# A change to a kernel

A Trainium2 kernel in raw Bass. Each change is traced through the code before it is run; then its result is given, and at the end why.

## The inputs

From the reference program:

~~~python
D_MODEL = 1024
BATCH = 1
SEQ = 512
DEPTH = 2
N_HEADS = 16
HEAD_DIM = D_MODEL // N_HEADS
D_FF = -(-8 * D_MODEL // (3 * 256)) * 256
N_A_LAYERS = DEPTH // 2
N_B_LAYERS = DEPTH - N_A_LAYERS
BLOCK = 128
ROPE_THETA = 10000.0
NORM_EPS = 1e-6
DILATED_BRANCHES = ((128, 1), (512, 4), (2048, 16))
DEPTH_2 = 1
CHUNK = 64
D_SHORT = D_MODEL
D_CONF = D_MODEL
SHORT_K = 3
CONF_K = 31
D_FF_2 = -(-8 * D_MODEL // (3 * 256)) * 256
N_MOD = 6
EPS = 1e-6
LN_EPS = 1e-5
SPLITS = (D_SHORT, 2 * D_SHORT, 3 * D_SHORT,
          3 * D_SHORT + D_CONF, 3 * D_SHORT + 2 * D_CONF,
          3 * D_SHORT + 2 * D_CONF + D_MODEL)
D_IN = 3 * D_SHORT + 2 * D_CONF + 2 * D_MODEL
_drawn_inputs = setup_inputs
def setup_inputs(seed=0):
    out = dict(first_inputs(seed))
    for name, value in second_inputs(seed + 1).items():
        if name != "x":
            out[name + "_2"] = value
    return out
def setup_inputs(seed=0):
    import zlib
    import numpy as np
    out = dict(_drawn_inputs(seed))
    spreads = {}
    factors = {'norm_mix': 3.285,
     'norm_kv': 8.0,
     'norm_ffn': 2.92,
     'norm_final': 2.728,
     'norm_mix_g_2': 3.016,
     'conv_conf_b_2': 27.103,
     'conf_ln_g_2': 51.937,
     'conf_ln_b_2': 183.037,
     'norm_ffn_g_2': 3.701}
    for name, (base, spread) in spreads.items():
        noise = np.random.default_rng([zlib.crc32(name.encode()), seed]).standard_normal(out[name].shape)
        drawn = base * np.exp(spread * noise) if base else spread * noise
        out[name] = __import__('jax').numpy.asarray(drawn.astype(out[name].dtype))
    for name, factor in factors.items():
        out[name] = (out[name] * factor).astype(out[name].dtype)
    return out
~~~

## The kernel

This version passes the check below. Parts that the changes do not touch are left out, as marked.

~~~python
from contextlib import ExitStack
import numpy as np
import concourse.bass as bass
from concourse import mybir
F32 = mybir.dt.float32
F32R = mybir.dt.float32r
BF16 = mybir.dt.bfloat16
ALU = mybir.AluOpType
ACT = mybir.ActivationFunctionType
P = 128
SEQ = 512
D = 1024
KD = D // P
HEADS = 16
HD = 64
# ... lines 16 to 20 left out
CONF_K = 31
EPS = 1e-6
LN_EPS = 1e-5
BLK = 128
NB = SEQ // BLK
# ... lines 26 to 29 left out
U_CONF, U_SHORT, U_GA, U_GB, U_CO, U_OUT = 100, 108, 120, 128, 132, 136
U_END = U_FFN[2] + (2 * FT + len(PARTS) * KD) // 2
CHUNKS = ((0, 384), (384, 768), (768, 1280))
OFF_K = {3: 0, 2: 128, 1: 384, 0: 768}
OFF_Q = {0: 0, 1: 128, 2: 384, 3: 768}
TRI = 1280
C_ID, C_ONE, C_NTRI, C_NONE, C_MASK, C_PERM, C_COS, C_SIN, C_COUNT = 0, 128, 256, 384, 512, 640, 768, 1280, 1792
C_ALL = C_COUNT + TRI
V_MIX0, V_MIX1, V_KV, V_FFN0, V_FFN1, V_FIN, V_MIX2, V_CB, V_LG, V_LB, V_FFN2, V_FIN2, V_C, V_ADA = (
    0, 8, 16, 24, 32, 40, 48, 56, 64, 72, 80, 88, 96, 104)
V_SW = V_ADA + 48
# ... lines 41 to 48 stand in the diff
    i, j = np.arange(P)[:, None], np.arange(P)[None, :]
    t[:, C_ID:C_ID + P] = i == j
    t[:, C_ONE:C_ONE + P] = 1.0
# ... lines 52 to 54 left out
    half = HD // 2
    for m in range(P):
        head, r = divmod(m, HD)
        if r < half:
# ... lines 59 to 74 left out
def wait(eng, sem, value):
    if isinstance(value, int) and value <= 0:
        return
    eng.wait_ge(sem, value)
def wait_apart(eng, sem, value, passed):
    eng.wait_ge(sem, value)
    if not isinstance(value, int):
        eng.sem_inc(passed, 1)
def loop(eng, lo, hi, body, peel=False):
    if peel:
        body(lo)
        lo += 1
    with eng.Fori(lo, hi) as i:
        body(i)
def build_program(nc, x_t, const_d, vec_d, stream, ada_w, out_t):
    with ExitStack() as ctx:
        def sb(name, shape, dt=F32, stack=ctx):
            return stack.enter_context(nc.sbuf_tensor(name, shape, dt))
        def sem(name):
            return ctx.enter_context(nc.semaphore(name))
        h = sb("h", [P, KD, SEQ])
        xh, xl = sb("xh", [P, KD, SEQ], F32R), sb("xl", [P, KD, SEQ], F32R)
        yh, yl = sb("yh", [P, KD, SEQ], F32R), sb("yl", [P, KD, SEQ], F32R)
# ... lines 98 to 104 left out
        rstd = sb("rstd", [P, SEQ])
        ssum = sb("ssum", [P, SEQ])
        sq = [sb(f"sq{s}", [P, SEQ]) for s in range(2)]
        tmp = [sb(f"tmp{s}", [P, SEQ]) for s in range(2)]
        modc = sb("modc", [P, 48])
        cs = sb("cs", [P, KD])
        small = sb("small", [P, 16])
# ... lines 112 to 116 left out
        with ExitStack() as r:
            ma, sgb = sb("ma", [P, KD, SEQ], F32, r), sb("sgb", [P, KD, SEQ], F32, r)
        x2h, x2l = sb("x2h", [P, KD, SEQ], F32R), sb("x2l", [P, KD, SEQ], F32R)
        with ExitStack() as r:
# ... lines 121 to 126 left out
            ez, sp = sb("ez", [P, TRI], F32, r), sb("sp", [P, TRI], F32, r)
# ... lines 128 to 132 left out
        PADC = CONF_K - 1
        PADS = SHORT_K - 1
        cin = sb("cin", [P, KD, PADC + SEQ])
        acc = sb("acc", [P, KD, SEQ])
        csb, sgt = sb("csb", [P, SEQ]), sb("sgt", [P, SEQ])
        cv = sb("cv", [P, PADS + SEQ])
        G = [ctx.enter_context(nc.psum_tensor(f"G{s}", [P, SEQ], F32)) for s in range(2)]
        Z = [ctx.enter_context(nc.psum_tensor(f"Z{s}", [P, SEQ], F32)) for s in range(3)]
        O = ctx.enter_context(nc.psum_tensor("O", [P, SEQ], F32))
        T = ctx.enter_context(nc.psum_tensor("T", [P, SEQ], F32))
        M = ctx.enter_context(nc.psum_tensor("M", [P, SEQ], F32))
        in_h, in_vec, in_con = sem("in_h"), sem("in_vec"), sem("in_con")
        landed = [sem("landed0"), sem("landed1")]
        w_hi, w_lo = sem("w_hi"), sem("w_lo")
        used = sem("used")
        evac = [sem("evac0"), sem("evac1")]
        consts = sem("consts")
        cs_ready = sem("cs_ready")
# ... lines 151 to 157 left out
        x_hi, x_lo = sem("x_hi"), sem("x_lo")
# ... lines 159 to 164 left out
        v_tr, v_nat = sem("v_tr"), sem("v_nat")
        perm, rot = sem("perm"), sem("rot")
# ... lines 167 to 173 stand in the diff
        ada_fold, ada_sum, ada_mm = sem("ada_fold"), sem("ada_sum"), sem("ada_mm")
        modc_ready, gmc_ready, y_ready = sem("modc_ready"), sem("gmc_ready"), sem("y_ready")
        padded = sem("padded")
        tap_d, tap_p = sem("tap_d"), sem("tap_p")
        u_ready, u_added = sem("u_ready"), sem("u_added")
        s_tap = sem("s_tap")
        s_hi, s_lo = sem("s_hi"), sem("s_lo")
        mean_ready, centred, ln_t, ln_s, u_hi, u_lo = [
            sem(n) for n in ("mean_ready", "centred", "ln_t", "ln_s", "u_hi", "u_lo")]
        mix_t, mix_hi, mix_lo = sem("mix_t"), sem("mix_hi"), sem("mix_lo")
        done, stored = sem("done"), sem("stored")
        passed = sem("passed")
# ... lines 186 to 188 left out
        def tile(buf, n):
            return buf[:, n, :] if isinstance(n, int) else buf[:, bass.ds(n, 1), :].rearrange("p a s -> p (a s)")
        def col(buf, n):
            return buf[:, n:n + 1] if isinstance(n, int) else buf[:, bass.ds(n, 1)]
        ident = con[:, C_ID:C_ID + P]
        ones = con[:, C_ONE:C_ONE + P]
        Q_IN, Q_FFN0, Q_MID, Q_FFN1, Q_FIN, Q_MIX2, Q_VAR, Q_FFN2, Q_OUT = range(9)
        S_IN, S_FFN0, S_MID, S_FFN1, S_FIN, S_MIX2, S_MEAN, S_VAR, S_FFN2, S_OUT = range(10)
        @block.sync
        def _(eng):
            def load(u, s):
                wait(eng, w_lo, 2 * (u - 1) + s + 1)
# ... lines 201 to 209 stand in the diff
            for which in range(2):
                u = U_FFN[which]
                for part, nt in enumerate(PARTS):
                    with eng.Fori(at, u + nt) as v:
                        load(v, 0)
                        load(v, 1)
                    u += nt
                    idx = 12 * which + 4 * part - u
                    def with_ada(v):
                        for s in range(2):
                            load(v, s)
                            j = 2 * (v + idx) + s
                            wait(eng, ada_sum, j - 1)
                            src = ada_w[j] if isinstance(j, int) else ada_w[bass.ds(j, 1)].rearrange("a p k c -> (a p) k c")
                            eng.dma_start(araw[s][:, :, :], src).then_inc(ada_land[s], 16)
                    loop(eng, u, u + KD // 2, with_ada, peel=which + part == 0)
                    u += KD // 2
                    at = u
# ... lines 228 to 235 left out
        def _(eng):
            def split_hi(u, s):
                if isinstance(u, int) and u >= U_END:
                    return
                wait(eng, landed[s], 16 * (u + 1))
                wait(eng, used, 2 * (u - 1) + s + 1)
                eng.activation(wh[s][:, :, :], raw[s][:, :, :], ACT.Copy).then_inc(w_hi, 1)
            def square(n, s, count, src, ready, value):
                wait_apart(eng, ready, value, passed)
                if not isinstance(count, int) or count > 1:
                    wait_apart(eng, sq_added, count - 1, passed)
                eng.activation(sq[s][:, :], tile(src, n), ACT.Square).then_inc(sq_ready, 1)
# ... lines 248 to 361 left out
            def ffn(which, hid, last):
                u, f = U_FFN[which], FT * which
                for part, nt in enumerate(PARTS):
                    with eng.Fori(u, u + nt) as v:
# ... lines 366 to 373 left out
                        else:
# ... lines 375 to 378 left out
                            wait_apart(eng, evac[1], v + 1, passed)
                            eng.activation(tile(hid, n), csb[:, :], ACT.Copy).then_inc(a_hi, 1)
                    u, f = u + nt, f + nt
                    if part < len(PARTS) - 1:
                        with eng.Fori(u, u + KD // 2) as v:
                            split_hi(v + 1, 0)
                            split_hi(v + 1, 1)
# ... lines 386 to 388 left out
            def modulated(shift, dst, before):
                with eng.Fori(0, KD // 2) as i:
                    for s in range(2):
                        n = 2 * i + s
                        wait_apart(eng, mod_t, n + before + 1, passed)
                        eng.activation(tile(dst, n), tmp[s][:, :], ACT.Identity,
# ... lines 395 to 407 stand in the diff
            ffn(0, yh, lambda u: residual(u, Q_MID, V_MIX1, V_KV))
            eng.preload_act_table_set("natural_log_exp_and_others")
            attention(1)
            residual(U_WO[1], Q_FFN1, V_FFN1)
            ffn(1, yh, lambda u: residual(u, Q_FIN))
            for n in range(KD):
                square(n, n % 2, 8 * Q_MIX2 + n, h, y_ready, n + 1)
# ... lines 415 to 424 stand in the diff
                        g = 3 * par + j
                        return U_SHORT + 3 * i + g // 2, g % 2
                    u, s = step(0)
                    split_hi(u + 1, s)
                    eng.wait_ge(used, 2 * u + s + 1)
                    up, sp_ = step(-2)
                    eng.wait_ge(evac[sp_], up + 1)
                    eng.activation(csb[:, :], G[s][:, :], ACT.Copy).then_inc(evac[s], 1)
                    for j in (1, 2):
                        u, s = step(j)
                        split_hi(u + 1, s)
                    wait_apart(eng, evac[s], u + 1, passed)
                    eng.activation(tile(yh, 2 * i + par), sq[0][:, :], ACT.Copy).then_inc(s_hi, 1)
            with eng.Fori(U_GA, U_GA + KD) as u:
                split_hi(u + 1, 0)
                eng.wait_ge(used, 2 * u + 1)
# ... lines 441 to 453 stand in the diff
                               bias=vec[:, V_LB + n:V_LB + n + 1]).then_inc(ln_s, 1)
                eng.wait_ge(ln_s, n + 1)
                eng.activation(yh[:, n, :], acc[:, n, :], ACT.Copy).then_inc(u_hi, 1)
            with eng.Fori(U_CO, U_CO + KD // 2) as u:
                for s in range(2):
                    n = 2 * (u - U_CO) + s
                    split_hi(u + 1, s)
                    wait_apart(eng, mix_t, n + 1, passed)
                    eng.activation(tile(xh, n), tmp[s][:, :], ACT.Copy).then_inc(mix_hi, 1)
# ... lines 463 to 466 left out
        def _(eng):
            def split_lo(u, s):
                if isinstance(u, int) and u >= U_END:
                    return
                eng.wait_ge(w_hi, 2 * u + s + 1)
                eng.tensor_tensor(wl[s][:, :, :], raw[s][:, :, :], f32(wh[s][:, :, :]), ALU.subtract).then_inc(w_lo, 1)
# ... lines 473 to 506 left out
            def attention(layer):
                base = PAIRS * layer
                def slot(i, par, gemm=True, attn=True):
# ... lines 510 to 514 left out
                    def project(j):
                        u, s = step(j)
                        eng.wait_ge(used, 2 * u + s + 1)
                        if j < 2:
                            wait(eng, qk_lo, 2 * gp)
                        else:
                            wait(eng, v_tr, gp)
                        if j == 0:
                            eng.scalar_tensor_tensor(qkv[j][:, :], G[s][:, :], HD ** -0.5, rstd[:, :], ALU.mult,
                                                     ALU.mult).then_inc(evac[s], 1)
                        else:
                            eng.tensor_tensor(qkv[j][:, :], G[s][:, :], rstd[:, :], ALU.mult).then_inc(evac[s], 1)
                        split_lo(u + 1, s)
                    def scores_a(hh):
                        n = 3 * (2 * a + hh)
                        for c, (lo, hi) in enumerate(CHUNKS):
                            eng.wait_ge(z_ln, n + c + 1)
                            eng.scalar_tensor_tensor(sp[:, lo:hi], Z[c][:, 0:hi - lo], 0.0, ez[:, lo:hi], ALU.max,
                                                     ALU.add).then_inc(sp_ready, 1)
# ... lines 534 to 536 left out
                    def maxima_b(hh):
                        n = 2 * a + hh
                        for b in range(NB):
# ... lines 540 to 542 left out
                            wait_apart(eng, z_done, 3 * (2 * (gp - 1) + hh) + c + 1, passed)
                            eng.tensor_tensor_reduce(sp[:, o:o + w], Z[c][:, z0:z0 + w],
                                                     con[:, C_COUNT + o:C_COUNT + o + w], 1.0, -3e38, ALU.add,
                                                     ALU.max, small[:, b:b + 1]).then_inc(zmax, 1)
                        eng.wait_ge(zmax, NB * n + NB)
                        eng.tensor_scalar(small[:, 4:8], small[:, 0:4], -1.0, None, ALU.mult).then_inc(zneg, 1)
                    def inverse_b(hh):
# ... lines 550 to 555 stand in the diff
                        eng.tensor_copy(sp[:, lo:hi], Z[1][:, 0:hi - lo]).then_inc(p_cp_d, 1)
                    def rotate(j):
                        eng.wait_ge(perm, 2 * p + j + 1)
                        eng.tensor_tensor(tmp[j][:, :], T[:, :], con[:, C_SIN:C_SIN + SEQ], ALU.mult).then_inc(rot, 1)
                    def out_lo():
                        eng.wait_ge(o_hi, gp)
                        eng.tensor_tensor(tile(yl, a), O[:, :], f32(tile(yh, a)), ALU.subtract).then_inc(o_lo, 1)
# ... lines 563 to 626 left out
            def modulated(gm, shift, hi, lo, before, x_before):
                with eng.Fori(0, KD // 2) as i:
                    for s in range(2):
                        n = 2 * i + s
                        eng.wait_ge(x_lo, n + x_before - 1)
                        eng.scalar_tensor_tensor(tmp[s][:, :], tile(h, n), col(gmc, gm + n), rstd[:, :], ALU.mult,
                                                 ALU.mult).then_inc(mod_t, 1)
                    for s in range(2):
                        n = 2 * i + s
                        eng.wait_ge(x_hi, n + x_before + 1)
# ... lines 637 to 665 stand in the diff
            statistic(S_IN, EPS)
            eng.wait_ge(rstd_ready, 1)
            attention(0)
            residual(U_WO[0], x_before=KD, gains=V_FFN0)
            statistic(S_FFN0, EPS)
            eng.wait_ge(rstd_ready, 2)
            ffn(0, lambda u: residual(u, x_before=2 * KD, gains=V_MIX1, x2_before=0, gains2=V_KV))
# ... lines 673 to 680 left out
            eng.tensor_tensor(modc[:, :], M[:, 0:48], vec[:, V_ADA:V_ADA + 48], ALU.add).then_inc(modc_ready, 1)
            eng.wait_ge(modc_ready, 1)
            for at, scale, gain in ((0, M_SC1, V_MIX2), (KD, M_SC2, V_FFN2)):
                eng.scalar_tensor_tensor(gmc[:, at:at + KD], modc[:, scale:scale + KD], 1.0, vec[:, gain:gain + KD],
                                         ALU.add, ALU.mult).then_inc(gmc_ready, 1)
            statistic(S_FIN, EPS)
            eng.wait_ge(rstd_ready, 5)
            for n in range(KD):
                eng.scalar_tensor_tensor(h[:, n, :], h[:, n, :], vec[:, V_FIN + n:V_FIN + n + 1], rstd[:, :],
                                         ALU.mult, ALU.mult).then_inc(y_ready, 1)
            statistic(S_MIX2, EPS)
            eng.wait_ge(rstd_ready, 6)
            eng.wait_ge(gmc_ready, 2)
# ... lines 694 to 707 stand in the diff
                        g = 3 * par + j
# ... lines 709 to 715 stand in the diff
                    eng.wait_ge(used, 2 * u + s + 1)
                    wait(eng, s_lo, n)
# ... lines 718 to 724 stand in the diff
                            eng.wait_ge(evac[sv], uv + 1)
                            eng.tensor_scalar(sq[1][:, :], cv[:, 0:SEQ], weight, None, ALU.mult).then_inc(s_tap, 1)
                        else:
                            eng.wait_ge(s_tap, SHORT_K * n + k)
                            eng.scalar_tensor_tensor(sq[1][:, :], cv[:, k:k + SEQ], weight, sq[1][:, :], ALU.mult,
                                                     ALU.add).then_inc(s_tap, 1)
                    u, s = step(2)
                    eng.wait_ge(s_tap, SHORT_K * n + SHORT_K)
# ... lines 733 to 769 stand in the diff
                eng.tensor_tensor(acc[:, n, :], acc[:, n, :], rstd[:, :], ALU.mult).then_inc(ln_t, 1)
                if n >= 2:
# ... lines 772 to 774 left out
            eng.wait_ge(evac[1], U_GB)
            def mix(u):
                for s in range(2):
                    n = 2 * (u - U_CO) + s
                    wait(eng, mix_lo, n - 1)
                    eng.wait_ge(used, 2 * u + s + 1)
                    eng.tensor_tensor(tmp[s][:, :], G[s][:, :], tile(sgb, n), ALU.mult).then_inc(evac[s], 1)
                    split_lo(u + 1, s)
                    eng.wait_ge(evac[s], u + 1)
                    eng.tensor_tensor(tmp[s][:, :], tmp[s][:, :], tile(ma, n), ALU.add).then_inc(mix_t, 1)
                    eng.wait_ge(mix_hi, n + 1)
                    eng.tensor_tensor(tile(xl, n), tmp[s][:, :], f32(tile(xh, n)), ALU.subtract).then_inc(mix_lo, 1)
# ... lines 787 to 798 left out
        def _(eng):
# ... lines 800 to 815 left out
            def attention(layer):
                base = PAIRS * layer
                def slot(i, par, gemm=True, attn=True):
                    p = 2 * i + par
                    a, gp = p - 1, p + base
                    def lo(dst_h, dst_l, j):
                        eng.wait_ge(qk_hi, 2 * gp + j + 1)
                        eng.tensor_tensor(dst_l[par][:, :], qkv[j][:, :], f32(dst_h[par][:, :]),
                                          ALU.subtract).then_inc(qk_lo, 1)
                    def scores_a(hh):
# ... lines 826 to 837 stand in the diff
                                          ALU.mult).then_inc(roped_c, 1)
                        eng.wait_ge(roped_c, 2 * p + j + 1)
                        eng.tensor_tensor(qkv[j][:, :], qkv[j][:, :], tmp[j][:, :], ALU.add).then_inc(roped, 1)
                    if layer == 0:
                        if attn:
                            scores_a(0)
                        if gemm:
                            lo(qh, ql, 0)
                        if attn:
                            scores_a(1)
# ... lines 848 to 861 stand in the diff
                with eng.Fori(0, PAIRS // 2 - 1) as i:
                    slot(i, 1)
                    slot(i + 1, 0)
                slot(PAIRS // 2 - 1, 1)
                slot(PAIRS // 2, 0, gemm=False)
            def fold_ada(which, part, rnd=None):
                def pair(idx):
                    for s in range(2):
                        j = 2 * idx + s
                        eng.wait_ge(ada_land[s], 16 * (idx + 1))
                        wait(eng, ada_sum, j)
                        eng.tensor_tensor(aprod[:, :, :], araw[s][:, :, :],
                                          cs[:, :].unsqueeze(2).to_broadcast([P, KD, P]), ALU.mult).then_inc(ada_fold, 1)
                        for m, half in enumerate((4, 2)):
                            eng.wait_ge(ada_fold, 3 * j + m + 1)
                            eng.tensor_tensor(aprod[:, 0:half, :], aprod[:, 0:half, :], aprod[:, half:2 * half, :],
                                              ALU.add).then_inc(ada_fold, 1)
# ... lines 879 to 886 left out
            def ffn(which, hid_h, hid_l, rnd):
                f = FT * which
                for part, nt in enumerate(PARTS):
                    def hidden(m):
                        n = m - f
                        if which < 2:
# ... lines 893 to 895 left out
                            wait(eng, a_lo, m)
                            eng.tensor_tensor(af[:, :], si[:, :], us[:, :], ALU.mult).then_inc(a_raw, 1)
                            eng.wait_ge(a_hi, m + 1)
                            eng.tensor_tensor(tile(hid_l, n), af[:, :], f32(tile(hid_h, n)), ALU.subtract)\
                               .then_inc(a_lo, 1)
                        else:
                            eng.wait_ge(a_hi, m + 1)
                            eng.tensor_tensor(tile(hid_l, n), csb[:, :], f32(tile(hid_h, n)), ALU.subtract)\
                               .then_inc(a_lo, 1)
                    loop(eng, f, f + nt, hidden, peel=f == 0)
                    f += nt
                    if which < 2:
# ... lines 908 to 915 stand in the diff
                    if m == 0:
                        wait(eng, u_ready, t)
                        eng.tensor_tensor(tmp[0][:, :], src, weight, ALU.mult).then_inc(tap_p, 1)
                    else:
                        before = NP_OPS * t + 2 * m - 1
                        eng.wait_ge(tap_p, before)
                        eng.tensor_tensor(tmp[1][:, :], src, weight, ALU.mult).then_inc(tap_p, 1)
                        eng.wait_ge(tap_p, before + 1)
                        eng.tensor_tensor(tmp[0][:, :], tmp[0][:, :], tmp[1][:, :], ALU.add).then_inc(tap_p, 1)
            def add_u(t):
                eng.wait_ge(u_ready, t + 1)
                wait(eng, u_added, t)
                eng.tensor_tensor(ssum[:, :], ssum[:, :], tile(acc, t), ALU.add).then_inc(u_added, 1)
# ... lines 929 to 937 left out
            ffn(0, yh, yl, Q_MID)
# ... lines 939 to 942 left out
            ffn(1, yh, yl, Q_FIN)
            inverse_root(S_FIN, 6)
            eng.memset(cin[:, :, 0:PADC], 0.0).then_inc(padded, 1)
            eng.memset(cv[:, 0:PADS], 0.0).then_inc(padded, 1)
# ... lines 947 to 956 stand in the diff
            clear(8)
            add_round(Q_VAR)
# ... lines 959 to 961 left out
            ffn(2, xh, xl, Q_OUT)
            inverse_root(S_OUT, 11)
        @block.tensor
        def _(eng):
            def product(u, s, src_h, src_l, ready, before, kt=KD, ks=None):
                for k in (range(kt) if ks is None else ks):
                    if k == 0:
                        eng.wait_ge(w_lo, 2 * u + s + 1)
                        wait(eng, evac[s], u)
                    eng.wait_ge(ready, before + k + 1)
                    eng.matmul(G[s][:, :], wh[s][:, k, :], src_h[:, k, :], start=k == 0, stop=False)
                    eng.matmul(G[s][:, :], wh[s][:, k, :], src_l[:, k, :], start=False, stop=False)
                    mm = eng.matmul(G[s][:, :], wl[s][:, k, :], src_h[:, k, :], start=False, stop=k == kt - 1)
                    if k == kt - 1:
                        mm.then_inc(used, 1)
            def steps(u0, pairs, src_h, src_l, ready, before, kt=KD):
                with eng.Fori(u0, u0 + pairs) as u:
                    for s in range(2):
                        product(u, s, src_h, src_l, ready, before, kt)
            def statistic(ready, count):
                eng.wait_ge(ready, count)
                for b in range(NB):
                    mm = eng.matmul(O[:, b:b + 1], ssum[:, BLK * b:BLK * b + BLK], ones[:, 0:1], start=True, stop=True)
# ... lines 985 to 988 left out
            def attention(layer):
                base = PAIRS * layer
                x_before = 2 * KD * layer
                def slot(i, par, gemm=True, attn=True):
# ... lines 993 to 997 left out
                    def project(lo, hi):
                        if not gemm:
                            return
                        for j in range(3):
                            ks = range(max(lo - 8 * j, 0), min(hi - 8 * j, 8))
                            u, s = step(j)
                            if len(ks) == 0:
                                continue
                            if layer == 1 and j > 0:
                                product(u, s, x2h, x2l, x2_lo, 0, ks=ks)
                            else:
                                product(u, s, xh, xl, x_lo, x_before, ks=ks)
                    def scores(hh):
# ... lines 1011 to 1013 left out
                        for c in range(3):
                            strips = {0: (3, 2), 1: (1,), 2: (0,)}[c] if layer == 0 else {0: (0, 1), 1: (2,), 2: (3,)}[c]
                            for m, b in enumerate(strips):
# ... lines 1017 to 1029 left out
                                for x, y in ((0, 0), (0, 1), (1, 0)):
                                    mm = eng.matmul(out, st[x][rows, blk], mv[y][rows, cols],
                                                    start=(m == 0 and x == 0 and y == 0), stop=False,
                                                    skip_group_check=True)
                                if layer == 0:
                                    mm = eng.matmul(out[:, 0:BLK], idb[:, :], maskb[:, :], start=False, stop=False,
                                                    skip_group_check=True)
                            mm.then_inc(z_done, 1)
                    def cumulate(hh):
                        n = 3 * (2 * a + hh)
                        for c, strips in enumerate(((3, 2), (1,), (0,))):
                            eng.wait_ge(sp_lo, n + c + 1)
                            for b in strips:
                                o = OFF_K[b] - CHUNKS[c][0]
                                for later in range(b, NB):
                                    w = SEQ - BLK * later
                                    at = o + BLK * (later - b)
                                    for part in (sph, spl):
                                        mm = eng.matmul(Z[c][:, at:at + w], (ntri if later == b else nones)[:, :],
                                                        part[:, OFF_K[later]:OFF_K[later] + w], start=False,
# ... lines 1050 to 1062 stand in the diff
                        n = 2 * a + hh
                        if hh == 0:
                            eng.wait_ge(v_nat, gp)
                        for b in (3, 2, 1, 0):
# ... lines 1067 to 1073 left out
                            src = (wa if layer == 0 else sp)[:, OFF_K[b]:OFF_K[b] + w]
                            mm = eng.matmul(O[rows, BLK * b:SEQ], vn[ap][:, b, rows], src, start=b == 3, stop=b == 0,
                                            skip_group_check=True)
                        mm.then_inc(pv_done, 1)
                    def values():
# ... lines 1079 to 1082 left out
                        for b in range(NB):
                            mm = eng.transpose(T[:, BLK * b:BLK * b + BLK], qkv[2][:, BLK * b:BLK * b + BLK], ident)
                        mm.then_inc(v_tr, 1)
                    def swap(j):
                        u, s = step(j)
                        eng.wait_ge(evac[s], u + 1)
                        if j == 0:
                            wait(eng, v_nat, gp)
# ... lines 1091 to 1094 left out
                    if layer == 0:
                        if attn:
                            scores(0)
# ... lines 1098 to 1116 stand in the diff
                        project(0, 4)
                        if attn:
                            scores(0)
                            values()
                        project(4, 8)
                        if not attn:
                            statistic(sq_added, KD * (Q_MID + 1))
                        project(8, 10)
# ... lines 1125 to 1143 left out
                with eng.Fori(0, PAIRS // 2 - 1) as i:
# ... lines 1145 to 1147 left out
                slot(PAIRS // 2, 0, gemm=False)
            def ffn(which, src_h, src_l, hid_h, hid_l, x_before, stat_idx=None, count=None):
                u, f = U_FFN[which], FT * which
                for part, nt in enumerate(PARTS):
# ... lines 1152 to 1160 stand in the diff
                    u += nt
                    with eng.Fori(u, u + KD // 2) as v:
                        for s in range(2):
                            product(v, s, hid_h, hid_l, a_lo, f, nt)
                            if which < 2:
                                j = 2 * (v + (12 * which + 4 * part - u)) + s
# ... lines 1167 to 1170 left out
            eng.wait_ge(in_con, 16)
            eng.wait_ge(consts, 4)
            attention(0)
            steps(U_WO[0], 4, yh, yl, o_lo, 0)
            ffn(0, xh, xl, yh, yl, KD, S_FFN0, KD * (Q_FFN0 + 1))
            attention(1)
            steps(U_WO[1], 4, yh, yl, o_lo, PAIRS)
            ffn(1, xh, xl, yh, yl, 3 * KD, S_FFN1, KD * (Q_FFN1 + 1))
            statistic(sq_added, KD * (Q_FIN + 1))
            spread_root(S_FIN)
# ... lines 1181 to 1194 stand in the diff
            spread_root(S_FFN2)
            ffn(2, yh, yl, xh, xl, 5 * KD)
            statistic(sq_added, KD * (Q_OUT + 1))
            spread_root(S_OUT)
def tiles(w):
    k, n = w.shape
    return w.reshape(k // P, P, n // P, P).transpose(2, 1, 0, 3)
def ffn_tiles(gate, up, down):
    g, u, at = tiles(gate), tiles(up), 0
# ... lines 1204 to 1213 left out
def kernel(**inp):
# ... lines 1215 to 1217 left out
    turn = lambda *ts: np.stack(ts, 1).reshape(-1, P, KD, P)
    qkv_a, kv = tiles(a["w_qkv_a"][0]), tiles(a["w_kv"])
    w_in = tiles(a["w_in_2"][0])
    b_s, c_s, v_s, v_c, gl_c, g_a, g_b = [w_in[KD * i:KD * i + KD] for i in range(7)]
    stream = np.concatenate(
        [turn(qkv_a[0:8], qkv_a[8:16], qkv_a[16:24]), tiles(a["w_o_a"][0])]
# ... lines 1224 to 1230 stand in the diff
    vectors = np.concatenate(
        [columns(v) for v in (
# ... lines 1233 to 1235 left out
        + [w.reshape(k, KD, P).transpose(2, 1, 0).reshape(P, KD * k)
           for w, k in ((a["conv_short_w_2"][0], SHORT_K), (a["conv_conf_w_2"][0], CONF_K))], 1)
    arrays = {
        "x_t": a["x"][0].T.reshape(KD, P, SEQ).transpose(1, 0, 2),
# ... lines 1240 to 1251 left out
~~~

## The check

Each version is built for the chip and then run in the instruction-level simulator with its race detector on. The run must end, and the outputs must be finite and agree with the reference within bounds. A version can fail by a data race, a semaphore race, a deadlock, NaN or inf, wrong values, a read of memory that it has not written, or a refusal by the build. The simulator fills memory that was never written with NaN and refuses most reads of bytes that still belong to an earlier tile.

## Change 1, to the kernel above

~~~diff
--- before.py
+++ after.py
@@ -41,8 +41,8 @@
 V_CW = V_SW + KD * SHORT_K
 V_ALL = V_CW + KD * CONF_K
 M_SH1, M_SC1, M_G1, M_SH2, M_SC2, M_G2 = 0, 8, 16, 24, 32, 40
-HALVES = ((range(0, 13), range(26, 28)), (range(13, 26), range(28, 31)))
-ND = sum(len(a) for a, _ in HALVES)
+ND = 21
+NV_OPS = ND + 1
 NP_OPS = 2 * (CONF_K - ND) - 1
 def constants():
     t = np.zeros((P, C_ALL), np.float32)
@@ -167,7 +167,7 @@
         roped_c, roped = sem("roped_c"), sem("roped")
         o_hi, o_lo = sem("o_hi"), sem("o_lo")
         zmax, zneg, p_exp, rden = sem("zmax"), sem("zneg"), sem("p_exp"), sem("rden")
-        p_norm, p_tr = sem("p_norm"), sem("p_tr")
+        den_diag, p_tr = sem("den_diag"), sem("p_tr")
         p_cp_a, p_cp_d = sem("p_cp_a"), sem("p_cp_d")
         silu, a_raw, a_hi, a_lo = sem("silu"), sem("a_raw"), sem("a_hi"), sem("a_lo")
         ada_land = [sem("ada_land0"), sem("ada_land1")]
@@ -201,9 +201,10 @@
                 g = 2 * u + s
                 src = stream[g] if isinstance(g, int) else stream[bass.ds(g, 1)].rearrange("a p k c -> (a p) k c")
                 eng.dma_start(raw[s][:, :, :], src).then_inc(landed[s], 16)
-            eng.dma_start(h[:, :, :], x_t).then_inc(in_h, 16)
+            load(0, 0)
             eng.dma_start(vec[:, :], vec_d).then_inc(in_vec, 16)
-            load(0, 0)
+            for n in range(KD):
+                eng.dma_start(h[:, n, :], x_t[:, n, :]).then_inc(in_h, 16)
             load(0, 1)
             eng.dma_start(con[:, :], const_d).then_inc(in_con, 16)
             at = 1
@@ -395,13 +396,13 @@
                                        bias=col(modc, shift + n)).then_inc(x_hi, 1)
             eng.wait_ge(in_vec, 16)
             eng.activation(cs[:, :], vec[:, V_C:V_C + KD], ACT.Silu).then_inc(cs_ready, 1)
-            eng.wait_ge(in_h, 16)
+            split_hi(0, 0)
             for n in range(KD):
-                if n < 2:
-                    split_hi(0, n)
+                eng.wait_ge(in_h, 16 * (n + 1))
                 eng.activation(xh[:, n, :], h[:, n, :], ACT.Copy,
                                scale=vec[:, V_MIX0 + n:V_MIX0 + n + 1]).then_inc(x_hi, 1)
-                square(n, n % 2, n, h, in_h, 16)
+                square(n, n % 2, n, h, in_h, 16 * (n + 1))
+            split_hi(0, 1)
             eng.preload_act_table_set("natural_log_exp_and_others")
             attention(0)
             residual(U_WO[0], Q_FFN0, V_FFN0)
@@ -415,10 +416,10 @@
             modulated(M_SH1, xh, 0)
             with eng.Fori(U_CONF, U_CONF + KD) as u:
                 split_hi(u + 1, 0)
+                eng.wait_ge(used, 2 * u + 1)
+                eng.wait_ge(evac[1], u)
+                eng.activation(sgt[:, :], G[0][:, :], ACT.Sigmoid).then_inc(evac[0], 1)
                 split_hi(u + 1, 1)
-                eng.wait_ge(used, 2 * u + 2)
-                eng.wait_ge(evac[0], u)
-                eng.activation(sgt[:, :], G[1][:, :], ACT.Sigmoid).then_inc(evac[1], 1)
             with eng.Fori(0, KD // 2) as i:
                 for par in range(2):
                     def step(j):
@@ -441,13 +442,15 @@
                 eng.wait_ge(evac[1], u)
                 eng.activation(sgt[:, :], G[0][:, :], ACT.Sigmoid).then_inc(evac[0], 1)
                 split_hi(u + 1, 1)
-            with eng.Fori(U_GB, U_GB + KD // 2) as u:
+            for u in range(U_GB, U_GB + KD // 2):
                 for s in range(2):
                     n = 2 * (u - U_GB) + s
                     split_hi(u + 1, s)
-                    wait_apart(eng, used, 2 * u + s + 1, passed)
-                    eng.activation(tile(sgb, n), G[s][:, :], ACT.Sigmoid).then_inc(evac[s], 1)
-                    square(n, s, 8 * Q_VAR + n, acc, centred, n + 1)
+                    eng.wait_ge(used, 2 * u + s + 1)
+                    eng.activation(sgb[:, n, :], G[s][:, :], ACT.Sigmoid).then_inc(evac[s], 1)
+                    for m in (2 * n, 2 * n + 1):
+                        if m < KD:
+                            square(m, m % 2, 8 * Q_VAR + m, acc, centred, m + 1)
             for n in range(KD):
                 eng.wait_ge(ln_t, n + 1)
                 eng.activation(acc[:, n, :], acc[:, n, :], ACT.Silu, scale=vec[:, V_LG + n:V_LG + n + 1],
@@ -550,6 +553,11 @@
                         n = 2 * a + hh
                         eng.wait_ge(p_exp, NB * n + NB)
                         eng.reciprocal(small[:, 12:16], small[:, 8:12]).then_inc(rden, 1)
+                        eng.wait_ge(rden, n + 1)
+                        eng.tensor_tensor(sq[hh][:, :].rearrange("p (b t) -> p b t", b=NB),
+                                          ident.unsqueeze(1).to_broadcast([P, NB, P]),
+                                          small[:, 12:16].unsqueeze(2).to_broadcast([P, NB, P]),
+                                          ALU.mult).then_inc(den_diag, 1)
                     def copy_b(hh):
                         lo, hi = CHUNKS[1]
                         eng.wait_ge(p_tr, 3 * (2 * a + hh) + 2)
@@ -637,29 +645,29 @@
                         eng.wait_ge(mod_t, n + before + 1)
                         eng.scalar_tensor_tensor(tile(lo, n), tmp[s][:, :], col(modc, shift + n), f32(tile(hi, n)),
                                                  ALU.add, ALU.subtract).then_inc(x_lo, 1)
-            def taps(t, half, part, tile_i):
-                ks = list(HALVES[half][0])
-                cut = [0, 4, 8, len(ks)]
-                for m in range(cut[part], cut[part + 1]):
-                    k = ks[m]
-                    done_before = ND * tile_i + k
-                    src = cin[:, :, k:k + SEQ]
+            def taps(t, part, parts):
+                for k in range(-(-ND * part // parts), -(-ND * (part + 1) // parts)):
+                    total = tile(acc, t) if k % 2 == 0 else rstd[:, :]
                     weight = col(vec, CONF_K * t + V_CW + k)
-                    if k == 0:
-                        eng.tensor_scalar(tile(acc, t), tile(src, t), weight, None, ALU.mult).then_inc(tap_d, 1)
+                    window = tile(cin[:, :, k:k + SEQ], t)
+                    if k == 1:
+                        wait(eng, tap_d, NV_OPS * t)
+                    if k < 2:
+                        eng.tensor_scalar(total, window, weight, None, ALU.mult).then_inc(tap_d, 1)
                     else:
-                        eng.wait_ge(tap_d, done_before)
-                        eng.scalar_tensor_tensor(tile(acc, t), tile(src, t), weight, tile(acc, t), ALU.mult,
-                                                 ALU.add).then_inc(tap_d, 1)
+                        eng.wait_ge(tap_d, NV_OPS * t + k - 1)
+                        eng.scalar_tensor_tensor(total, window, weight, total, ALU.mult, ALU.add).then_inc(tap_d, 1)
             def conv_end(t):
+                eng.wait_ge(tap_d, NV_OPS * t + ND)
+                eng.tensor_tensor(tile(acc, t), tile(acc, t), rstd[:, :], ALU.add).then_inc(tap_d, 1)
                 eng.wait_ge(tap_p, NP_OPS * t + NP_OPS)
-                eng.wait_ge(tap_d, ND * t + ND)
+                eng.wait_ge(tap_d, NV_OPS * t + NV_OPS)
                 eng.scalar_tensor_tensor(tile(acc, t), tile(acc, t), col(vec, V_CB + t), tmp[0][:, :], ALU.add,
                                          ALU.add).then_inc(u_ready, 1)
-            for s in range(2):
-                split_lo(0, s)
+            split_lo(0, 0)
             for n in range(KD):
                 operand_lo(xh, xl, n, vec[:, V_MIX0 + n:V_MIX0 + n + 1], x_hi, x_lo, n)
+            split_lo(0, 1)
             eng.wait_ge(in_con, 16)
             for dst, c in ((ntri, C_NTRI), (nones, C_NONE), (idb, C_ID), (maskb, C_MASK)):
                 eng.tensor_copy(dst[:, :], con[:, c:c + P]).then_inc(consts, 1)
@@ -694,14 +702,23 @@
             eng.wait_ge(y_ready, KD)
             modulated(0, M_SH1, xh, xl, 0, 4 * KD)
             eng.wait_ge(padded, 2)
-            with eng.Fori(U_CONF, U_CONF + KD) as u:
-                eng.wait_ge(evac[1], u + 1)
-                eng.tensor_tensor(cin[:, bass.ds(u - U_CONF, 1), PADC:].rearrange("p a s -> p (a s)"), G[0][:, :],
-                                  sgt[:, :], ALU.mult).then_inc(evac[0], 1)
-                split_lo(u + 1, 0)
-                split_lo(u + 1, 1)
-            eng.wait_ge(evac[0], U_CONF + KD)
+            def conf(t):
+                for m in range(4):
+                    n = 4 * t + m
+                    u = U_CONF + n
+                    split_lo(u + 1, 0)
+                    eng.wait_ge(used, 2 * u + 2)
+                    eng.wait_ge(evac[0], u + 1)
+                    eng.tensor_tensor(tile(cin[:, :, PADC:], n), G[1][:, :], sgt[:, :], ALU.mult).then_inc(evac[1], 1)
+                    split_lo(u + 1, 1)
+                    if m == 0:
+                        eng.wait_ge(evac[1], U_CONF + t + 1)
+                    taps(t, m, 4)
+                conv_end(t)
+            loop(eng, 0, 2, conf, peel=True)
+            eng.wait_ge(evac[1], U_CONF + KD)
             def short(i):
+                t = i + 2
                 for par in range(2):
                     n = 2 * i + par
                     def step(j):
@@ -709,7 +726,7 @@
                         return U_SHORT + 3 * i + g // 2, g % 2
                     u, s = step(0)
                     split_lo(u + 1, s)
-                    taps(i, par, 0, i)
+                    taps(t, 3 * par, 6)
                     uc, sc = u, s
                     u, s = step(1)
                     eng.wait_ge(evac[sc], uc + 1)
@@ -718,7 +735,7 @@
                     eng.tensor_tensor(cv[:, PADS:], G[s][:, :], csb[:, :], ALU.mult).then_inc(evac[s], 1)
                     split_lo(u + 1, s)
                     uv, sv = u, s
-                    taps(i, par, 1, i)
+                    taps(t, 3 * par + 1, 6)
                     for k in range(SHORT_K):
                         weight = col(vec, SHORT_K * n + V_SW + k)
                         if k == 0:
@@ -733,37 +750,47 @@
                     eng.wait_ge(used, 2 * u + s + 1)
                     eng.tensor_tensor(sq[0][:, :], G[s][:, :], sq[1][:, :], ALU.mult).then_inc(evac[s], 1)
                     split_lo(u + 1, s)
-                    taps(i, par, 2, i)
+                    taps(t, 3 * par + 2, 6)
                     eng.wait_ge(s_hi, n + 1)
                     eng.wait_ge(evac[s], u + 1)
                     eng.tensor_tensor(tile(yl, n), sq[0][:, :], f32(tile(yh, n)), ALU.subtract).then_inc(s_lo, 1)
-                conv_end(i)
+                conv_end(t)
             loop(eng, 0, KD // 2, short, peel=True)
-            with eng.Fori(0, KD // 2) as i:
-                for par in range(2):
-                    u = U_GA + 2 * i + par
+            with eng.Fori(0, 2) as i:
+                for m in range(4):
+                    t = i + 6
+                    n = 4 * i + m
+                    u = U_GA + n
                     split_lo(u + 1, 0)
-                    taps(i + KD // 2, par, 0, i + KD // 2)
-                    taps(i + KD // 2, par, 1, i + KD // 2)
+                    if m < 3:
+                        taps(t, 2 * m, 6)
                     eng.wait_ge(used, 2 * u + 2)
                     eng.wait_ge(evac[0], u + 1)
-                    eng.tensor_tensor(tile(ma, 2 * i + par), G[1][:, :], sgt[:, :], ALU.mult).then_inc(evac[1], 1)
+                    eng.tensor_tensor(tile(ma, n), G[1][:, :], sgt[:, :], ALU.mult).then_inc(evac[1], 1)
                     split_lo(u + 1, 1)
-                    taps(i + KD // 2, par, 2, i + KD // 2)
-                conv_end(i + KD // 2)
+                    if m < 3:
+                        taps(t, 2 * m + 1, 6)
+                    if m == 2:
+                        conv_end(t)
             eng.wait_ge(stat, S_MEAN + 1)
             eng.tensor_scalar(tmp[0][:, :], O[:, :], 1.0 / D, None, ALU.mult).then_inc(var_ready, 1)
             eng.wait_ge(var_ready, S_MEAN + 1)
             eng.wait_ge(u_ready, KD)
-            with eng.Fori(U_GB, U_GB + KD // 2) as u:
-                for s in range(2):
-                    n = 2 * (u - U_GB) + s
-                    eng.tensor_tensor(tile(acc, n), tile(acc, n), tmp[0][:, :], ALU.subtract).then_inc(centred, 1)
-                    split_lo(u + 1, s)
+            for n in range(KD):
+                eng.tensor_tensor(acc[:, n, :], acc[:, n, :], tmp[0][:, :], ALU.subtract).then_inc(centred, 1)
+                if n in (3, 7):
+                    split_lo(U_GB + 1, n // 4)
+            for s in range(2):
+                split_lo(U_GB + 2, s)
+            for s in range(2):
+                split_lo(U_GB + 3, s)
             statistic(S_VAR, LN_EPS)
+            split_lo(U_CO, 0)
             eng.wait_ge(rstd_ready, 7)
             eng.wait_ge(centred, KD)
             def ln_lo(n):
+                if n == 2:
+                    split_lo(U_CO, 1)
                 eng.wait_ge(u_hi, n + 1)
                 eng.tensor_tensor(yl[:, n, :], acc[:, n, :], f32(yh[:, n, :]), ALU.subtract).then_inc(u_lo, 1)
             for n in range(KD):
@@ -826,12 +853,6 @@
                         for c, (x, y) in enumerate(CHUNKS):
                             eng.wait_ge(sp_hi, 3 * (2 * a + hh) + c + 1)
                             eng.tensor_tensor(spl[:, x:y], sp[:, x:y], f32(sph[:, x:y]), ALU.subtract).then_inc(sp_lo, 1)
-                    def normalise_b(hh):
-                        wait_apart(eng, rden, 2 * a + hh + 1, passed)
-                        for b in range(NB):
-                            o, w = OFF_Q[b], BLK * (b + 1)
-                            eng.tensor_scalar(ez[:, o:o + w], ez[:, o:o + w], small[:, 12 + b:13 + b], None,
-                                              ALU.mult).then_inc(p_norm, 1)
                     def rotate(j):
                         eng.wait_ge(rot, 2 * p + j + 1)
                         eng.tensor_tensor(qkv[j][:, :], qkv[j][:, :], con[:, C_COS:C_COS + SEQ],
@@ -848,14 +869,9 @@
                         if gemm:
                             lo(kh, kl, 1)
                     else:
-                        if attn:
-                            normalise_b(0)
                         if gemm:
                             rotate(0)
                             lo(qh, ql, 0)
-                        if attn:
-                            normalise_b(1)
-                        if gemm:
                             rotate(1)
                             lo(kh, kl, 1)
                 slot(0, 0, attn=False)
@@ -908,8 +924,8 @@
                         fold_ada(which, part, rnd if part == len(PARTS) - 1 else None)
                 if which == 2:
                     add_round(rnd)
-            def taps(t, half):
-                for k in HALVES[half][1]:
+            def taps(t):
+                for k in range(ND, CONF_K):
                     m = k - ND
                     src = tile(cin[:, :, k:k + SEQ], t)
                     weight = col(vec, CONF_K * t + V_CW + k).to_broadcast([P, SEQ])
@@ -947,10 +963,9 @@
             for n in range(KD):
                 add_square(n % 2, n + 8 * Q_MIX2)
             inverse_root(S_MIX2, 7)
-            eng.wait_ge(evac[0], U_CONF + KD)
             def conv(t):
-                taps(t, 0)
-                taps(t, 1)
+                eng.wait_ge(evac[1], U_CONF + t + 1)
+                taps(t)
                 add_u(t)
             loop(eng, 0, KD, conv, peel=True)
             eng.wait_ge(var_ready, S_MEAN + 1)
@@ -1050,13 +1065,14 @@
                                                         stop=False, skip_group_check=True)
                             mm.then_inc(cum, 1)
                     def transpose_b(hh):
-                        eng.wait_ge(p_norm, NB * (2 * a + hh) + NB)
+                        eng.wait_ge(den_diag, 2 * a + hh + 1)
                         for c, strips in enumerate(((3, 2), (1,), (0,))):
                             for b in strips:
                                 for q in range(b, NB):
                                     o = OFF_K[b] - CHUNKS[c][0] + BLK * (q - b)
                                     at = OFF_Q[q] + BLK * b
-                                    mm = eng.transpose(Z[c][:, o:o + BLK], ez[:, at:at + BLK], ident)
+                                    mm = eng.matmul(Z[c][:, o:o + BLK], ez[:, at:at + BLK], sq[hh][:, BLK * q:BLK * q + BLK],
+                                                start=True, stop=True)
                             mm.then_inc(p_tr, 1)
                     def weighted(hh):
                         rows = slice(HD * hh, HD * hh + HD)
@@ -1098,19 +1114,20 @@
                         project(0, 8)
                         if not attn:
                             statistic(sq_added, KD)
+                        project(8, 10)
                         if attn:
                             cumulate(0)
                             values()
-                        project(8, 12)
+                        project(10, 12)
                         if not attn:
                             spread_root(S_IN)
                         if attn:
                             weighted(0)
                             scores(1)
-                        project(12, 20)
+                        project(12, 22)
                         if attn:
                             cumulate(1)
-                        project(20, 24)
+                        project(22, 24)
                         if attn:
                             weighted(1)
                     else:
@@ -1152,9 +1169,9 @@
                     if part == 0 and stat_idx is not None:
                         product(u, 0, src_h, src_l, x_lo, x_before)
                         statistic(sq_added, count)
-                        product(u, 1, src_h, src_l, x_lo, x_before, ks=range(0, 3))
+                        product(u, 1, src_h, src_l, x_lo, x_before, ks=range(0, 7))
                         spread_root(stat_idx)
-                        product(u, 1, src_h, src_l, x_lo, x_before, ks=range(3, KD))
+                        product(u, 1, src_h, src_l, x_lo, x_before, ks=range(7, KD))
                         steps(u + 1, nt - 1, src_h, src_l, x_lo, x_before)
                     else:
                         steps(u, nt, src_h, src_l, x_lo, x_before)
@@ -1181,14 +1198,21 @@
             statistic(sq_added, KD * (Q_MIX2 + 1))
             spread_root(S_MIX2)
             steps(U_CONF, 8 + 12, xh, xl, x_lo, 4 * KD)
-            with eng.Fori(U_GA, U_GA + KD) as u:
+            with eng.Fori(U_GA, U_GA + KD - 1) as u:
                 product(u, 0, xh, xl, x_lo, 4 * KD)
                 product(u, 1, yh, yl, s_lo, 0)
+            u = U_GA + KD - 1
+            product(u, 0, xh, xl, x_lo, 4 * KD)
+            product(u, 1, yh, yl, s_lo, 0, ks=range(0, 4))
             eng.wait_ge(u_added, KD)
             eng.matmul(O[:, :], ones, ssum[:, :], start=True, stop=True).then_inc(stat, 1)
-            steps(U_GB, 4, xh, xl, x_lo, 4 * KD)
+            product(u, 1, yh, yl, s_lo, 0, ks=range(4, KD))
+            steps(U_GB, 3, xh, xl, x_lo, 4 * KD)
+            u = U_GB + 3
             statistic(sq_added, KD * (Q_VAR + 1))
+            product(u, 0, xh, xl, x_lo, 4 * KD)
             spread_root(S_VAR)
+            product(u, 1, xh, xl, x_lo, 4 * KD)
             steps(U_CO, 4, yh, yl, u_lo, 0)
             steps(U_OUT, 4, xh, xl, mix_lo, 0)
             statistic(sq_added, KD * (Q_FFN2 + 1))
@@ -1224,7 +1248,7 @@
         + ffn_tiles(a["w_gate"][0], a["w_up"][0], a["w_down"][0])
         + [turn(tiles(a["w_q_b"][0]), kv[0:8], kv[8:16]), tiles(a["w_o_b"][0])]
         + ffn_tiles(a["w_gate"][1], a["w_up"][1], a["w_down"][1])
-        + [turn(v_c, gl_c), turn(c_s, v_s, b_s), turn(g_a, tiles(a["w_short_out_2"][0])), g_b,
+        + [turn(gl_c, v_c), turn(c_s, v_s, b_s), turn(g_a, tiles(a["w_short_out_2"][0])), g_b,
            tiles(a["w_conf_out_2"][0]), tiles(a["w_o_2"][0])]
         + ffn_tiles(a["w_ffn_in_2"][0][:, :DFF], a["w_ffn_in_2"][0][:, DFF:], a["w_ffn_out_2"][0]))
     assert stream.shape[0] == 2 * U_END
~~~

### Trace

1. Hunks in order.
 - Constants: `ND = 21`, `NV_OPS = 22`, `NP_OPS = 19`.
 - `p_norm` becomes `den_diag`.
 - Sync queue: `load(0, 0)` goes first, and `h` arrives as eight DMAs, all on `in_h`.
 - Scalar prologue: waits `in_h` at 16*(n+1); `split_hi(0, 1)` moves after the loop.
 - Scalar CONF: sigmoid reads G[0] and raises `evac[0]`. Scalar GB: unrolled, two squares per step.
 - Vector: `inverse_b` writes a diagonal into `sq[hh]`. Odd taps accumulate in `rstd`. `conf`, `short`, GA and GB are re-paced.
 - Pool: `normalise_b` is gone; taps are 21..30; waits move to `evac[1]`.
 - PE: `transpose_b` becomes a matmul with the diagonal; project splits, ffn split, GA tail and GB tail move.
 - Host: `turn(gl_c, v_c)`.

2. Input loads. The sync queue issues `eng.dma_start(h[:, n, :], x_t[:, n, :]).then_inc(in_h, 16)` for n = 0..7 with no wait between them. Scalar does `eng.wait_ge(in_h, 16 * (n + 1))`, then reads `h[:, n, :]`. At n = 0 the wait is for 16, while up to eight DMAs can be raising `in_h`. Does 16 mean that tile 0 has landed? The Trainium skill's DMA page says a DMA's 16 comes from up to 16 SDMA engines that finish independently, and that with two DMAs in flight on one semaphore a wait for 16*(k+1) can pass before DMA k has landed. Early engines of DMA 1 can supply increments that a late engine of DMA 0 has not given. The same page says completion is not FIFO per issuing engine. At n = 3 the wait is 64, which five or more transfers can reach together. Only n = 7 (128) is unambiguous.

3. Does anything else order them? The previous code had one DMA on `in_h` and one wait for 16. `landed[s]` is kept to one flight per slot by `wait(eng, w_lo, 2 * (u - 1) + s + 1)` in `load`. `in_vec` and `in_con` show one DMA each. No line holds the tile n+1 transfer until tile n is consumed: after `load(0, 0)` and the `vec` DMA the eight are issued back to back. So the waits for 16 to 112 can each be met by increments of different DMAs. This stands as a finding.

4. Prologue order otherwise. Scalar raises `w_hi` for (0,0), then (0,1). Vector does `split_lo(0, 0)`, operands, `split_lo(0, 1)`. PE needs `w_lo` 1 for its first product and 2 for step 1. No cycle arises.

5. `den_diag`. `sq[hh]` is viewed as [128, 4, 128]; `ident` is broadcast over blocks and `small[:, 12:16]` over columns. All operands are SBUF fp32 starting at partition 0, so they are legal for Vector. `eng.wait_ge(rden, n + 1)` covers the reciprocal. The matmul gives out[j, i] = ez[i, j] / den_i, the former normalised transpose; block q uses `sq[hh][:, BLK * q:...]`, matching `small[:, 12 + b]` under `OFF_Q[b]`. Each is a closed start/stop write, with no accumulation to lose.

6. Could `sq` still hold squares being added? PE passes `statistic(sq_added, KD * (Q_MID + 1))` in slot 0 before any layer-1 scores, and vector reaches `inverse_b` through `z_done`, `zmax` and `p_exp`. Rewriting `sq[hh]` one pair later follows a later `z_done`; the TensorE page says matmuls complete in program order, so the old reads are over.

7. `normalise_b` removed: its waits on `rden` and its writes to `ez` go. PE now gets `p_exp` through `den_diag`. Pool's `lo` still waits `qk_hi`. The scalar lines that write qh and `ez` are left out.

8. CONF swap. Host order now puts gl_c in G[0]. Scalar at u waits `used` 2u+1 and `evac[1]` u. Vector waits `used` 2u+2 and `evac[0]` u+1, then raises `evac[1]` to u+1. At u = 100, 103 and 107 PE's `evac[s] >= u` is met. Short's `step(-2)` at i = 0 asks `evac[0]` >= 108, which scalar's last sigmoid supplies.

9. Taps. In four parts the cuts are 0, 6, 11, 16, 21; in six they are 0, 4, 7, 11, 14, 18, 21. k = 2 waits 22t+1, so tap 0 is done; k = 3 waits 22t+2, so tap 1 is done. k = 1 waits 22t, after the merge of the previous tile has read `rstd`. For t = 0, `modulated` has ended its `rstd` reads, since its last waits need `mod_t`. `conv_end` waits 22t+21, merges, then waits 22t+22. Tiles are 0..1 in `conf`, 2..5 in `short` and 6..7 in GA.

10. Pool taps: m = 0..9 gives 1 + 18 = 19 increments. `evac[1] >= U_CONF + t + 1` covers cin tile t. `tmp` was last read by `modulated`; vector raises this `evac[1]` after `used`, which PE raised after all `x_lo`. Tile t+1 waits `u_ready`.

11. GA tail. PE waits `u_added` 8 in the middle of product (127, 1). Vector runs `conv_end(7)` at m = 2, before m = 3 asks `used` 256, so there is no cycle. O is a different bank from G[1].

12. GB. Scalar n = 0 needs `used` 257 and `centred` 2. Vector's `split_lo(129, 0)` follows n = 3, `split_lo(129, 1)` follows n = 7, and the splits for 130 and 131 come next. Scalar's `split_hi(130, 0)` needs `used` 259, fed by the first of these. Squares end at n = 3 with m = 7. PE then takes the statistic, product (131, 0), the spread and product (131, 1). `split_lo(132, 0)` needs scalar n = 6 and product (131, 0), with no vector input missing. `split_lo(132, 1)` in `ln_lo(2)` needs product (131, 1), which follows the spread. The bodies of `spread_root` and `inverse_root` are left out.

13. Project split: step 1's k = 0 needs `w_lo` and `evac` of the previous slot's step 2. Vector reaches that before the current slot's scores, which `cumulate(0)` already needed. In ffn, ks 0..6 need only `x_lo`, and vector's residual call comes before its `statistic`.

14. Weighing. The re-paced loops, the borrowed `rstd` and the diagonal in `sq` close. What remains is the set of intermediate waits on `in_h`, shared by eight unordered DMAs at the very start. A race detector meets it first, as a semaphore race. The doubt is whether the detector treats same-queue DMA completions as ordered. Forecast: failure by a semaphore race on `in_h`.

Verdict before the run: it fails with a semaphore race (chance of passing: 34 in 100).

### Result

The version failed with a semaphore race.

~~~text
SemaphoreRace: Activation (I-617) waits for semaphore $100 in_h >= 16, which can be met by SP (I-54) (incremented it to 16) and also by SP (I-61) (incremented it to 128): on hardware the wait may pass after either.
~~~

## Trying a fix

Steps 2 and 3 found this. Activation (I-617) is the `in_h` wait for 16. SP (I-54) and SP (I-61), the likely first and last tile loads, raise the count to 16 and 128. Each tile needs its own semaphore; spacing the loads would serialise what the change split.

~~~diff
--- before.py
+++ after.py
@@ -142,5 +142,5 @@
         T = ctx.enter_context(nc.psum_tensor("T", [P, SEQ], F32))
         M = ctx.enter_context(nc.psum_tensor("M", [P, SEQ], F32))
-        in_h, in_vec, in_con = sem("in_h"), sem("in_vec"), sem("in_con")
+        in_h, in_vec, in_con = [sem(f"in_h{n}") for n in range(KD)], sem("in_vec"), sem("in_con")
         landed = [sem("landed0"), sem("landed1")]
         w_hi, w_lo = sem("w_hi"), sem("w_lo")
@@ -205,5 +205,5 @@
             eng.dma_start(vec[:, :], vec_d).then_inc(in_vec, 16)
             for n in range(KD):
-                eng.dma_start(h[:, n, :], x_t[:, n, :]).then_inc(in_h, 16)
+                eng.dma_start(h[:, n, :], x_t[:, n, :]).then_inc(in_h[n], 16)
             load(0, 1)
             eng.dma_start(con[:, :], const_d).then_inc(in_con, 16)
@@ -399,8 +399,8 @@
             split_hi(0, 0)
             for n in range(KD):
-                eng.wait_ge(in_h, 16 * (n + 1))
+                eng.wait_ge(in_h[n], 16)
                 eng.activation(xh[:, n, :], h[:, n, :], ACT.Copy,
                                scale=vec[:, V_MIX0 + n:V_MIX0 + n + 1]).then_inc(x_hi, 1)
-                square(n, n % 2, n, h, in_h, 16 * (n + 1))
+                square(n, n % 2, n, h, in_h[n], 16)
             split_hi(0, 1)
             eng.preload_act_table_set("natural_log_exp_and_others")
~~~

Each `in_h[n]` gets increments from one DMA only, so 16 means that tile n has landed, for the copy and for `square` alike. Seven more semaphores are needed, likely within the 256 on the core, of which some are reserved. A left-out line that still uses `in_h` as one semaphore would break the build. The larger doubt is a later fault hidden so far, in the re-paced taps, the diagonal in `sq` or the GB tail, though the trace closes those. Chance of passing: 72 in 100.

The patched version passed the check.

The run confirms that one semaphore per tile removes the race and that no left-out line needed `in_h` as a single semaphore. The patch cures the fault. It adds no order between the eight loads and gives up only seven more semaphores. The sentence "Each tile needs its own semaphore" is too strict: one wait for 128 before the first copy would also be sound, but tile 0 would then wait for all eight loads. The other hunks passed only together, so none is proven alone, and the patched version was not run on a chip.

## Why change 1 failed

Where several transfers raise one semaphore, an increment that a wait did not count is safe only when it is ordered after the wait or after the increments that were counted. The rule is the checker's, and the Trainium skill's DMA page cited in step 2 supports it. Before the change a single DMA made the whole count.

A chip could give wrong values too: the page reports stale partitions in such a case on trn2. Here `xh` and the squares could be taken from parts of `h` not yet landed.

The trace in hindsight. The forecast was right, and by the real cause. Steps 2 and 3 decided it.

One detail in step 3 is false: "one DMA on `in_h` and one wait for 16". The old prologue had nine waits for 16, the `eng.wait_ge(in_h, 16)` and one in each of the eight `square(n, n % 2, n, h, in_h, 16)` calls. All were safe, because a single DMA made the count. Step 13 also says too much with "ks 0..6 need only `x_lo`": in `product`, k = 0 waits for `w_lo` and `evac[s]` as well, as it did before the change; the added ks 3..6 need `x_lo` alone.

The result settles the doubt in step 14: the checker does not treat the increments that these same-queue loads make on `in_h` as ordered when it judges a wait for a partial total. Steps 7 and 12 lean on left-out lines. The patched version keeps the re-paced loops and the diagonal in `sq`, so the closures there agree with its pass.

To carry over. When one load is cut into several DMAs, check whether a consumer waits for a partial total of a semaphore that several transfers raise. Such a wait is sound only where every increment that it does not count is ordered after the wait or after the counted increments. Where nothing gives that order, wait for the sum of all the transfers or give each its own semaphore.
